# A change to a kernel

A Trainium2 kernel in raw Bass. Each change is traced through the code before it is run; then its result is given, and at the end why.

## The inputs

From the reference program:

~~~python
D_MODEL = 1024
BATCH = 1
SEQ = 1024
DEPTH = 2
DEC_BATCH = 8
DEC_SEQ = 8
PAST_LEN = 1024
PAGE_SIZE = 128
N_META = 16
N_MIXERS = 2
N_POOL_LAYERS = (DEPTH + 1) // 2
N_MLA_LAYERS = DEPTH // 2
POOL_WINDOWS = (2, 4, 8, 16)
N_POOL_GROUPS = len(POOL_WINDOWS)
POOL_GROUP = D_MODEL // N_POOL_GROUPS
POOL_STATE = max(POOL_WINDOWS) - 1
N_HEADS = 8
QK_NOPE = 128
QK_ROPE = 64
V_HEAD = 128
Q_LORA = D_MODEL // 2
KV_LORA = D_MODEL // 4
KV_ROW = KV_LORA + QK_ROPE
ROPE_THETA = 10000.0
SOFTMAX_SCALE = (QK_NOPE + QK_ROPE) ** -0.5
Q_BLOCK = 128
D_FF = -(-(8 * D_MODEL) // (3 * 256)) * 256
ALPHA = (2 * DEPTH) ** 0.25
BETA = (8 * DEPTH) ** -0.25
LN_EPS = 1e-5
RMS_EPS = 1e-6
NEG_INF = -1e30
kernel_name = "hybrid_pool_mla_deepnorm_step"
~~~

The reference program's inputs, by name, type and shape:

~~~text
x_prompt: float32 [1, 1024, 1024]
x_sample: float32 [8, 8, 1024]
state_pool_l0: float32 [8, 15, 1024]
cache_mla_l1: float32 [80, 128, 320]
state_pool_l2: float32 [8, 15, 1024]
cache_mla_l3: float32 [80, 128, 320]
page_table: int32 [8, 8]
meta_tokens: float32 [16, 1024]
pool_w: float32 [1, 4, 256, 256]
pool_scale: float32 [1, 1024]
mla_w_dq: float32 [1, 1024, 512]
mla_g_q: float32 [1, 512]
mla_w_uq: float32 [1, 512, 8, 192]
mla_w_dkv: float32 [1, 1024, 320]
mla_g_kv: float32 [1, 256]
mla_w_uk: float32 [1, 256, 8, 128]
mla_w_uv: float32 [1, 256, 8, 128]
mla_w_o: float32 [1, 1024, 1024]
ffn_w_gate: float32 [2, 1024, 2816]
ffn_w_up: float32 [2, 1024, 2816]
ffn_w_down: float32 [2, 2816, 1024]
ln_g: float32 [2, 2, 1024]
ln_b: float32 [2, 2, 1024]
~~~

## The kernel

This version passes the check below. Parts that the changes do not touch are left out, as marked.

~~~python
from contextlib import ExitStack
import concourse.bass as bass
from concourse import mybir
F32 = mybir.dt.float32
F32R = mybir.dt.float32r
BF16 = mybir.dt.bfloat16
I32 = mybir.dt.int32
ALU = mybir.AluOpType
ACT = mybir.ActivationFunctionType
AX_X = mybir.AxisListType.X
AX_XY = mybir.AxisListType.XY
P = 128
D = 1024
DC = D // P
SEQ = 1024
META = 16
NSEQ = 8
NEW = 8
NS = NSEQ * NEW
PAST = 1024
PAGE = 128
NPAGE = PAST // PAGE
KEYS = SEQ + META
TOK = KEYS + NS
NT = 9
# ... lines 26 to 30 left out
H = 8
NOPE = 128
ROPE = 64
HALF = ROPE // 2
VH = 128
QL = 512
QC = QL // P
KVL = 256
KC = KVL // P
ROW = KVL + ROPE
# ... lines 41 to 56 left out
BANKS = 4
SHARE_FIRST = [(1, 1, 0)] * 4 + [(0, 1, 0)] * 3 + [(0, 0, 0)] * 2
SHARE_ODD = [(0, 1, 1), (0, 2, 1), (1, 1, 1), (0, 1, 1), (0, 2, 2), (1, 2, 1), (1, 2, 1), (1, 1, 1), (0, 1, 1)]
# ... lines 60 to 65 stand in the diff
def cols(t):
    return slice(t * P, t * P + rows(t))
def hybrid_trunk(nc, a):
    ctx = ExitStack()
    with ctx:
        BASE = 16512
        def place(name, shape, dt, offset):
            return nc.alloc_sbuf_tensor_at(name, shape, dt, offset=BASE + offset)
        def run_of(start, *specs):
            made, at = [], start
            for name, shape, dt in specs:
                made.append(place(name, shape, dt, at))
                n = 2 if dt == BF16 else 4
                for k in shape[1:]:
                    n *= k
                at += (n + 31) // 32 * 32
            assert at + BASE <= 229368, (specs[-1][0], at)
            return made, at
        def sem(name):
            return ctx.enter_context(nc.semaphore(name))
        (XR, XH, XL, GB, RAWG, RAWD, OT8, IDF, IDB, MASK, MASK8, COS, SIN, BNS, MV, SD, RS, NM, EPS, EPR,
         PTAB), FREE = run_of(
            0,
# ... lines 89 to 95 stand in the diff
            ("EPS", [P, 1], F32), ("EPR", [P, 1], F32), ("PTAB", [1, NSEQ * NPAGE], I32))
        XH_AT = NT * D * 4
        XL_AT = XH_AT + DC * TOK * 4
        (WGH, WGL, WDH, WDL), FFN_H = run_of(
# ... lines 100 to 106 left out
        (PW, PLT, ST, BC, BP, BM, B8, BS, PSC, CST), _ = run_of(
            FFN_H,
            ("PW", [P, NG, 2, GC], F32), ("PLT", [P, 2, DC, P], F32), ("ST", [P, D], F32),
            ("BC", [P, NG, P], F32), ("BP", [P, NG, P], F32), ("BM", [P, NG, P], F32),
            ("B8", [P, NG, TAIL], F32), ("BS", [P, NG, TAIL], F32), ("PSC", [P, NG, GC], F32),
            ("CST", [P, P + NEW], F32))
        (WKH, WKL, WDH2, WDL2), _ = run_of(
            FFN_END, ("WKH", [P, DC, ROW], F32R), ("WKL", [P, DC, ROW], F32R),
            ("WDH2", [P, D], F32R), ("WDL2", [P, D], F32R))
# ... lines 116 to 122 left out
        MT = place("MT", [P, DC, TOK], F32, XH_AT)
# ... lines 124 to 130 left out
        (QLT, QPS), FREE2 = run_of(
            FREE, ("QLT", [P, KC, NSEQ, H, NEW], F32),
            ("QPS", [ROPE, NSEQ, H, NEW], F32))
        (QR, QT1, QT2, QO), _ = run_of(
            FREE2, ("QR", [P, 2, H, 2, HALF], F32),
            ("QT1", [P, H, 2, HALF], F32), ("QT2", [P, H, 2, HALF], F32), ("QO", [P, 2, H, 2, HALF], F32))
        (QTH, KTH, VT, PR, PTS, ORW, WUQ, WUK, WUV, WOP, KRH, KRL, MX, SM, RI), _ = run_of(
            FREE2,
            ("QTH", [P, 2, TOK], F32R), ("KTH", [P, 2, KEYS], F32R), ("VT", [P, NCH, 2, VH], F32),
            ("PR", [P, 2, NCH * P], F32), ("PTS", [P, 2, NCH, P], F32), ("ORW", [P, 2, VH], F32),
# ... lines 141 to 155 stand in the diff
        ps = ctx.enter_context(nc.psum_tensor("ps", [P, 8, 512], F32))
        def start_at_one(eng, *sems):
            for x in sems:
                eng.sem_inc(x, 1)
        def slot(s):
            return (s + 1) % 3
        def bank2(b, r, n=1024):
            return ps[0:r, b:b + 2, :].rearrange("p a b -> p (a b)")[:, 0:n]
        s_in = [sem(f"s_x{t}") for t in range(NT)]
        s_band, s_cst, s_pw, s_cast, s_scaled = sem("s_band"), sem("s_cst"), sem("s_pw"), sem("s_cast"), sem("s_scaled")
        s_pool, s_pla, s_pld, s_pmm = sem("s_pool"), sem("s_pla"), sem("s_pld"), sem("s_pmm")
        s_row = [sem(f"s_row{k}") for k in range(4)]
        s_gb, s_bs, s_mv, s_sd, s_rs, s_xn, s_lp, s_lv, s_xr, s_tr, s_xh, s_xl = [sem(n) for n in (
            "s_gb", "s_bs", "s_mv", "s_sd", "s_rs", "s_xn", "s_lp", "s_lv", "s_xr", "s_tr", "s_xh", "s_xl")]
        s_out, s_eps, s_past_pe, s_past_dve = sem("s_out"), sem("s_eps"), sem("s_past_pe"), sem("s_past_dve")
        s_y = sem("s_y")
        f_raw, f_rawd = [sem(f"f_raw{l}") for l in (0, 1)], [sem(f"f_rawd{l}") for l in (0, 1)]
        f_ghi, f_glo = [sem(f"f_ghi{l}") for l in (0, 1)], [sem(f"f_glo{l}") for l in (0, 1)]
        f_dhi, f_dlo = [sem(f"f_dhi{l}") for l in (0, 1)], [sem(f"f_dlo{l}") for l in (0, 1)]
        f_gmm, f_umm = [sem(f"f_gmm{l}") for l in (0, 1)], [sem(f"f_umm{l}") for l in (0, 1)]
        f_sil, f_hf = [sem(f"f_sil{l}") for l in (0, 1)], [sem(f"f_hf{l}") for l in (0, 1)]
        f_hh, f_hl = [sem(f"f_hh{l}") for l in (0, 1)], [sem(f"f_hl{l}") for l in (0, 1)]
        f_dmm = [sem(f"f_dmm{l}") for l in (0, 1)]
        m_wl, m_whi, m_wlo, m_g = sem("m_wl"), sem("m_whi"), sem("m_wlo"), sem("m_g")
        m_row = [sem("m_row0"), sem("m_row1")]
        m_kmm, m_qmm, m_cp, m_sq, m_sd, m_ri = (sem("m_kmm"), sem("m_qmm"), sem("m_cp"), sem("m_sq"),
                                                sem("m_sd"), sem("m_ri"))
        m_nrm, m_rt, m_ro, m_dup, m_tr, m_eva, m_evd = (sem("m_nrm"), sem("m_rt"), sem("m_ro"), sem("m_dup"),
                                                        sem("m_tr"), sem("m_eva"), sem("m_evd"))
        q_w, q_mm, q_cp, q_rt, q_ro, q_tr, q_ev, q_t8, q_e8 = [sem(n) for n in (
            "q_w", "q_mm", "q_cp", "q_rt", "q_ro", "q_tr", "q_ev", "q_t8", "q_e8")]
        h_w, h_wo = [sem("h_w0"), sem("h_w1")], [sem("h_wo0"), sem("h_wo1")]
        h_fill, h_fa, h_fd, h_qh, h_ql, h_kr, h_init, h_z = [sem(n) for n in (
            "h_fill", "h_fa", "h_fd", "h_qh", "h_ql", "h_kr", "h_init", "h_z")]
        h_s, h_mx, h_ex, h_sm, h_ri, h_t, h_ta, h_td, h_pv, h_oe, h_to, h_te = [sem(n) for n in (
            "h_s", "h_mx", "h_ex", "h_sm", "h_ri", "h_t", "h_ta", "h_td", "h_pv", "h_oe", "h_to",
            "h_te")]
        c_pg, c_nr = [sem(f"c_pg{b}") for b in range(3)], [sem(f"c_nr{b}") for b in range(3)]
        c_tt, c_tm = sem("c_tt"), sem("c_tm")
# ... lines 195 to 202 stand in the diff
        EXTRA = 6
        ORDER = ((7, 8, 6, 0, 5, 1, 4, 2, 3), (0, 7, 8, 6, 3, 5, 1, 4, 2))
        NQ = len(ORDER[0])
        UNITS = [(h, q) for h in range(H) for q in ORDER[h % 2]]
        NU = len(UNITS)
# ... lines 208 to 255 left out
        SIDE = projection(0)
# ... lines 257 to 276 left out
        NSIDE = len(SIDE)
        SIDE_ACT = [f for f, (kind, h, k) in enumerate(SIDE) if kind in "qktl" or (kind, k) == ("v", 1)]
        SIDE_DVE = [f for f, (kind, h, k) in enumerate(SIDE) if kind in "qko" or (kind, k % 2) == ("v", 0)]
# ... lines 280 to 292 left out
        def evacuate_side(eng, copy, f, low):
# ... lines 294 to 297 left out
            eng.wait_ge(h_fill, f + 1)
            if kind in "qk":
                high, low_part = (QTH, QTL) if kind == "q" else (KTH, KTL)
# ... lines 301 to 304 left out
                eng.wait_ge(h_fa, act_sides(f))
# ... lines 306 to 316 left out
            t, half = k // 2, slice(512 * (k % 2), 512 * (k % 2) + 512)
            if h > 0:
                eng.wait_ge(h_fd, dve_sides(SIDE.index(("o", h - 1, k))))
            return eng.tensor_tensor(XR[:, t, half], XR[:, t, half], src, ALU.add)
        def evacuate_probabilities(eng, copy, u, k, g):
            eng.wait_ge(h_t, k + 1)
            if u >= 2:
                eng.wait_ge(h_pv, u - 1)
            return copy(PTS[:, u % 2, g[0]:g[0] + len(g), :],
                        ps[:, 4 + k % 2, 0:len(g) * P].rearrange("p (m n) -> p m n", n=P))
        def evacuate_pages(eng, copy, s, k):
            eng.wait_ge(c_x, 6 * s + k + 1)
# ... lines 329 to 335 stand in the diff
            own = [u for u in range(t + 1) if (u in ln_vector(k)) == (t in ln_vector(k))]
            if t in ln_vector(k):
# ... lines 338 to 346 left out
        def ln_deviation(act, k, t, r, m):
            act.wait_ge(s_mv, NT * k + t + 1)
            act.activation(SD[0:r, m:m + 1], MV[0:r, m, 1:2], ACT.Sqrt, bias=EPS[0:r, :]).then_inc(s_sd, 1)
        def ln_rows(act, k, t, r, m):
            act.wait_ge(s_rs, 2 * (NT * k + t + 1))
            row = XR[0:r, bass.ds(t, 1), :].rearrange("p o n -> p (o n)")
            act.activation(row, row, ACT.Identity, bias=NM[0:r, m:m + 1], scale=RS[0:r, m:m + 1]).then_inc(s_xn, 1)
# ... lines 354 to 375 left out
        def _(sp):
# ... lines 377 to 381 left out
            for t in range(NT - 1):
# ... lines 383 to 386 left out
                                 ).then_inc(s_pw, 16)
                if t == 2:
# ... lines 389 to 395 stand in the diff
                                 ).then_inc(s_cst, 16)
                    sp.dma_start(COS[:], a["c_cos"]).then_inc(s_cst, 16)
                    sp.dma_start(SIN[:], a["c_sin"]).then_inc(s_cst, 16)
            sp.dma_start(PTAB[:], a["page_table"].rearrange("(o s) n -> o (s n)", o=1)).then_inc(c_pt, 16)
            sp.dma_start(a["o_pool_prompt"][0], a["x_prompt"][0, SEQ - STATE:SEQ, :]).then_inc(s_out, 16)
            sp.dma_start(a["o_pool_sample"][:, 0:STATE - NEW, :], a["state_pool_l0"][:, NEW:STATE, :]
                         ).then_inc(s_out, 16)
            sp.dma_start(a["o_pool_sample"][:, STATE - NEW:STATE, :], a["x_sample"]).then_inc(s_out, 16)
# ... lines 404 to 411 left out
            def load_down(l, n):
                sp.dma_start(RAWD[:], a["ffn_w_down"][l][bass.ds(n * P, P), :]).then_inc(f_rawd[l], 16)
# ... lines 414 to 439 left out
            for t in range(NT):
# ... lines 441 to 445 left out
                else:
                    sp.dma_start(a["o_mla_prompt"][0, 0:META, :], KVR[0:META, t % 2, 0:ROW]).then_inc(m_row[t % 2], 16)
                    sp.dma_start(a["o_mla_sample"].rearrange("s t r -> (s t) r"),
                                 KVR[META:TAIL, t % 2, 0:ROW]).then_inc(m_row[t % 2], 16)
            sp.wait_ge(m_kmm, NT)
            def head_weights(h):
                if h >= 2:
                    sp.wait_ge(h_fill, SIDE.index(("l", h - 2, 0)) + 1)
# ... lines 454 to 460 left out
            def output_weights(h):
                if h >= 2:
                    sp.wait_ge(h_fill, SIDE.index(("o", h - 2, 2 * NT - 3)) + 1)
                sp.dma_start(WOP[:, h % 2, :], a["mla_w_o"][0, h * VH:(h + 1) * VH, :]).then_inc(h_wo[h % 2], 16)
# ... lines 465 to 474 left out
            sp.wait_ge(h_pv, NU)
            sp.wait_ge(c_pt, 16)
            def load_sequence(s, b, used=None):
                pages = [sp.value_load(PTAB[0:1, bass.ds(s * NPAGE + k, 1)], min_val=0,
                                       max_val=a["cache_mla_l1"].shape[0] - 1) for k in range(NPAGE)]
                if used is not None:
                    sp.wait_ge(c_pv, 1 + used)
# ... lines 482 to 496 stand in the diff
            ffn_loads(1)
            for t in range(NT):
# ... lines 499 to 508 left out
        def _(pe):
# ... lines 510 to 514 left out
            def passed():
                pe.sem_inc(s_past_pe, 1)
# ... lines 517 to 592 left out
            def down_tile(l, n, even, t):
# ... lines 594 to 598 left out
                for half in (0, 1):
                    ds = slice(half * 512, half * 512 + 512)
# ... lines 601 to 603 left out
            def last_down(l, t):
# ... lines 605 to 608 left out
                for half in (0, 1):
                    ds = slice(half * 512, half * 512 + 512)
# ... lines 611 to 718 left out
            def side(f):
# ... lines 720 to 752 left out
                else:
# ... lines 754 to 756 left out
                    t, half = k // 2, slice(512 * (k % 2), 512 * (k % 2) + 512)
                    ins = pe.matmul(ps[:, b, :], OT[:, s, cols(t)], WOP[:, s, half], start=True, stop=True)
                ins.then_inc(h_fill, 1)
            def score_piece(u, bank, lo, hi):
# ... lines 761 to 764 left out
                ks = slice(lo, hi)
# ... lines 766 to 802 left out
            def values(u):
# ... lines 804 to 814 left out
                ins.then_inc(h_pv, 1)
# ... lines 816 to 838 left out
            out_transpose(NU - 1)
            for f in LAST_SIDE:
                side(f)
            pe.wait_ge(h_fa, len(SIDE_ACT))
# ... lines 843 to 934 stand in the diff
            for h in range(H):
                for c in range(KC):
                    ins = pe.matmul(ps[:, 0, h * NS:(h + 1) * NS], WUVA[:, c, h, :],
                                    OLT[:, c, h].rearrange("p s t -> p (s t)"), start=(c == 0), stop=(c == KC - 1))
            ins.then_inc(c_oo, 1)
            for t in (0, 1):
                ln_transposes(2, t)
            pe.wait_ge(c_ov, 1)
# ... lines 943 to 947 left out
            ins.then_inc(c_wm, 1)
# ... lines 949 to 951 left out
        def _(act):
# ... lines 953 to 1098 left out
            def exponentials(u):
# ... lines 1100 to 1110 left out
                if last:
                    act.activation(PR[0:r, u % 2, n - 256:n], ps[0:r, EXTRA, 0:256], ACT.Exp,
                                   bias=MX[0:r, m, 2:3], accum_out=SM[0:r, m, 1:2]).then_inc(h_ex, 1)
            def output_rows(u):
                m, r = u % (2 * NQ), unit_q(UNITS[u][1])[1]
                act.wait_ge(h_pv, u + 1)
                act.wait_ge(h_ri, u + 1)
                copy(ORW[0:r, u % 2, :], ps[0:r, 3, 0:VH], RI[0:r, m:m + 1]).then_inc(h_oe, 1)
# ... lines 1119 to 1122 left out
            for u in range(NU):
# ... lines 1124 to 1132 left out
                    side_act(f)
                output_rows(u)
                for f in PLAN[u][2]:
# ... lines 1136 to 1190 stand in the diff
            norm_rows([NSEQ - 1], [slot(NSEQ - 1)])
            swiglu(1)
        @block.vector
        def _(dve):
            start_at_one(dve, c_xd, c_tt, c_ot)
# ... lines 1196 to 1198 left out
            def ln_statistics(k, t, r, m):
                if k > 0 or t > 0:
                    dve.wait_ge(s_mv, NT * k + t)
                for half in (0, 1):
                    dve.bn_stats(BNS[0:r, half, :],
                                 XR[0:r, bass.ds(t, 1), 512 * half:512 * half + 512].rearrange("p o n -> p (o n)")
                                 ).then_inc(s_bs, 1)
                dve.wait_ge(s_bs, 2 * (NT * k + t + 1))
                if k == 2 and r == P:
                    dve.sem_inc(s_past_dve, 1)
                dve.bn_aggr(MV[0:r, m, :], BNS[0:r]).then_inc(s_mv, 1)
            def ln_scales(k, t, r, m):
                one = slice(m, m + 1)
                dve.wait_ge(s_sd, NT * k + t + 1)
                dve.reciprocal(RS[0:r, one], SD[0:r, one]).then_inc(s_rs, 1)
                dve.wait_ge(s_rs, 2 * (NT * k + t) + 1)
                dve.tensor_scalar(NM[0:r, one], MV[0:r, m, 0:1], RS[0:r, one], -1.0, ALU.mult, ALU.mult
                                  ).then_inc(s_rs, 1)
            def ln_gain(k, t):
                r = rows(t)
                first = sum(len(ln_vector(j)) for j in range(k)) + ln_vector(k).index(t)
# ... lines 1220 to 1222 left out
                dve.wait_ge(s_lv, 2 * first + 1)
                dve.tensor_tensor(XR[0:r, t, :], XR[0:r, t, :], GB[0:r, 1, :], ALU.add).then_inc(s_lv, 1)
# ... lines 1225 to 1248 left out
            def pool_add(t):
                r = rows(t)
                dve.wait_ge(s_pmm, t + 1)
                dve.scalar_tensor_tensor(XR[0:r, t, :], XR[0:r, t, :], ALPHA, bank2(4, r), ALU.mult,
                                         ALU.add).then_inc(s_row[0], 1)
# ... lines 1254 to 1264 left out
                    pool_rows(t + 1)
                ln_step(0, t, lambda u: dve.wait_ge(s_row[0], u + 1), pool_add)
# ... lines 1267 to 1273 stand in the diff
                hi, lo = (WKH, WKL) if j < 2 else (WQH, WQL)
                dve.tensor_tensor(lo[:, part, :],
                                  RAWG[:].rearrange("p a b c -> p (a b c)")[:, 0:4 * LATENT_W[j][1]].rearrange(
                                      "p (c n) -> p c n", c=4),
                                  hi[:, part, :].bitcast(F32), ALU.subtract).then_inc(m_wlo, 1)
# ... lines 1279 to 1293 left out
            def down_add(l, n, even, t):
                r = rows(t)
                w = (NT * (0 if even else 1) + t) % 2
                for half in (0, 1):
                    ds = slice(half * 512, half * 512 + 512)
                    dve.wait_ge(f_dmm[l], 1 + 2 * NT * n + 2 * t + half + 1)
                    dve.wait_ge(s_row[2 * l + 1], 2 * NT * n + 2 * t + half + 1)
# ... lines 1301 to 1364 left out
            def copy(out, in_, scale=1.0):
                if scale == 1.0:
                    return dve.tensor_copy(out, in_)
                return dve.tensor_scalar(out, in_, scale, None, ALU.mult)
# ... lines 1369 to 1420 left out
            output_columns(NU - 1)
            for f in LAST_SIDE:
                side_dve(f)
# ... lines 1424 to 1431 stand in the diff
                dve.wait_ge(c_ex, 1 + 2 * s + 2)
# ... lines 1433 to 1472 stand in the diff
            ln_scales(2, NSEQ - 1, P, slot(NSEQ - 1))
            dve.wait_ge(c_oo, 1)
            dve.tensor_copy(OT8[:, :, META:TAIL], ps[:, 0, :].rearrange("p (h n) -> p h n", h=H)).then_inc(c_ov, 1)
            dve.wait_ge(c_wm, 1)
# ... lines 1477 to 1488 left out
        def _(pool):
            def ln_pool(k, tiles=range(NT)):
                own = [t for t in range(NT) if t not in ln_vector(k)]
                before = sum(NT - len(ln_vector(j)) for j in range(k))
                pool.wait_ge(s_gb, 32 * (k + 1))
                for n, t in enumerate(own):
                    if t not in tiles:
                        continue
                    row = XR[0:rows(t), t, :]
                    pool.wait_ge(s_xn, NT * k + t + 1)
                    pool.tensor_tensor(row, row, GB[0:rows(t), 0, :], ALU.mult).then_inc(s_lp, 1)
                    pool.wait_ge(s_lp, 2 * (before + n) + 1)
                    pool.tensor_tensor(row, row, GB[0:rows(t), 1, :], ALU.add).then_inc(s_lp, 1)
# ... lines 1502 to 1539 left out
            for t in range(NT):
                r = rows(t)
                pool.wait_ge(m_ro, 2 * t + 2)
                pool.tensor_copy(KVR[0:r, t % 2, ROW:ROW + ROPE], KVR[0:r, t % 2, KVL:ROW]).then_inc(m_dup, 1)
            def rope_queries(h, half):
# ... lines 1545 to 1547 left out
                pool.wait_ge(h_qh, 2 * h + half)
                pool.tensor_copy(QRS[ROPE * half:ROPE * half + ROPE, h % 2, :], QPT[at:at + ROPE, h // 2, :]
                                 ).then_inc(h_qh, 1)
            def rope_queries_low(h):
                at = ROPE * (h % 2)
                pool.wait_ge(h_qh, 2 * (h + 1))
                pool.tensor_tensor(QRS[at:at + ROPE, h % 2, :], QPT[at:at + ROPE, h // 2, :],
                                   QRS[at:at + ROPE, h % 2, :].bitcast(F32), ALU.subtract).then_inc(h_ql, 1)
# ... lines 1556 to 1560 left out
            pool.wait_ge(h_fill, 1)
# ... lines 1562 to 1565 left out
            for u in range(NU):
# ... lines 1567 to 1571 left out
                if h < H and step in ROPE_AFTER[:2]:
                    pool.wait_ge(h_z, u + 1)
                    rope_queries(h, ROPE_AFTER.index(step))
                    pool.wait_ge(h_qh, 2 * h + ROPE_AFTER.index(step) + 1)
                if h < H and step == ROPE_AFTER[2]:
# ... lines 1577 to 1583 stand in the diff
_IN = ["x_prompt", "x_sample", "state_pool_l0", "cache_mla_l1", "page_table", "meta_tokens", "pool_w", "pool_scale",
       "mla_w_dq", "mla_g_q", "mla_w_uq", "mla_w_dkv", "mla_g_kv", "mla_w_uk", "mla_w_uv", "mla_w_o", "ffn_w_gate",
       "ffn_w_up", "ffn_w_down", "ln_g", "ln_b"]
_OUT = [("o_y_prompt", (1, SEQ, D)), ("o_y_sample", (NSEQ, NEW, D)), ("o_pool_prompt", (1, STATE, D)),
        ("o_pool_sample", (NSEQ, STATE, D)), ("o_mla_prompt", (1, KEYS, ROW)), ("o_mla_sample", (NSEQ, NEW, ROW))]
def shape_constants():
# ... lines 1590 to 1594 left out
    for g, w in enumerate(WINDOWS):
# ... lines 1596 to 1602 left out
        for s in range(NSEQ):
            for t in range(NEW):
                col = META + s * NEW + t
                for e in range(STATE + t - w + 1, STATE + t + 1):
                    if e < STATE:
                        state[s * STATE + e, g, col] = f(1) / f(w)
                    else:
                        tail[META + s * NEW + e - STATE, g, col] = f(1) / f(w)
                tail[col, g, col] -= 1
    pos = np.zeros((P, NT), f)
    for t in range(NT - 1):
        pos[:, t] = META + t * P + np.arange(P)
    pos[0:META, NT - 1] = np.arange(META)
# ... lines 1616 to 1622 stand in the diff
        "c_mask_new": np.where(key > tok, f(-1e30), f(0)).astype(f),
        "c_cos": np.cos(ang).astype(f), "c_sin": np.sin(ang).astype(f),
    }
def kernel(**inputs):
    import numpy as np
# ... lines 1628 to 1640 left out
~~~

## The check

Each version is built for the chip and then run in the instruction-level simulator with its race detector on. The run must end, and the outputs must be finite and agree with the reference within bounds. A version can fail by a data race, a semaphore race, a deadlock, NaN or inf, wrong values, a read of memory that it has not written, or a refusal by the build. The simulator fills memory that was never written with NaN and refuses most reads of bytes that still belong to an earlier tile.

## Change 1, to the kernel above

~~~diff
--- before.py
+++ after.py
@@ -60,6 +60,7 @@
 SHARE_EVEN = [(0, 2, 1)] + [(1, 1, 1)] * 8
 SHARE_LAST = [(0, 0, 0)] + [(0, 1, 1)] * 8
 ROPE_AFTER = (2, 4, 6)
+POOL_TILES = ((0,), (), (), (1,), (2,), (3,), (4, 5, 6, 7))
 LATENT_W = (("mla_w_dkv", ROW), ("mla_w_dkv", ROW), ("mla_w_dq", QL), ("mla_w_dq", QL))
 def rows(t):
     return P if t < NT - 1 else TAIL
@@ -89,7 +90,7 @@
             ("XR", [P, NT, D], F32), ("XH", [P, DC, TOK], F32R), ("XL", [P, DC, TOK], F32R),
             ("GB", [P, 2, D], F32),
             ("RAWG", [P, 2, DC, P], F32), ("RAWD", [P, D], F32), ("OT8", [P, H, TAIL], F32),
-            ("IDF", [P, P], F32), ("IDB", [P, P], BF16), ("MASK", [P, P], BF16), ("MASK8", [NS, NEW], BF16),
+            ("IDF", [P, P], F32), ("IDB", [P, P], BF16), ("MASK", [P, P], BF16), ("MASK8", [P, NEW], BF16),
             ("COS", [P, NT, HALF], F32), ("SIN", [P, NT, HALF], F32),
             ("BNS", [P, 2, 6], F32), ("MV", [P, NT, 2], F32), ("SD", [P, NT], F32), ("RS", [P, NT], F32),
             ("NM", [P, NT], F32),
@@ -141,15 +142,20 @@
             ("WUQ", [P, 2, QC, NOPE], F32), ("WUK", [P, KC, 2, NOPE], F32), ("WUV", [P, KC, 2, VH], F32),
             ("WOP", [P, 2, D], F32), ("KRH", [P, KEYS], F32R), ("KRL", [P, KEYS], F32R),
             ("MX", [P, 18, 3], F32), ("SM", [P, 18, 3], F32), ("RI", [P, 18], F32))
-        (CR, NR, CT, CPT, PS, PST, OS, OLT, QLS, QPQ, KNEW, SMX, SSM, SRI, WUVA), _ = run_of(
+        (CR, NR, NRH, CH, PS, OS, OLT, QLS, QPQ, KNEW, SMX, SSM, SRI), _ = run_of(
             FREE2,
-            ("CR", [P, 3, NPAGE, ROW], F32), ("NR", [NEW, 3, KVL], F32),
-            ("CT", [P, KC, PAST], F32), ("CPT", [ROPE, PAST], F32),
-            ("PS", [NS, PAST + NEW], F32), ("PST", [P, NPAGE + 1, NS], F32), ("OS", [NS, KVL], F32),
+            ("CR", [P, 3, NPAGE, ROW], F32), ("NR", [P, 3, KVL], F32), ("NRH", [P, 2, KVL], F32R),
+            ("CH", [P, 2, NPAGE, KVL], F32R), ("PS", [P, (NPAGE + 1) * P], F32), ("OS", [P, KVL], F32),
             ("OLT", [P, KC, H, NSEQ, NEW], F32),
-            ("QLS", [P, 3, KC, NS], F32), ("QPQ", [ROPE, 3, NS], F32), ("KNEW", [P, 3, KC + 1, NEW], F32),
-            ("SMX", [NS, 3, 3], F32), ("SSM", [NS, 3, 3], F32), ("SRI", [NS, 3], F32),
-            ("WUVA", [P, KC, H, VH], F32))
+            ("QLS", [P, 3, KC, 2 * NS], F32), ("QPQ", [P, 3, 2 * NS], F32), ("KNEW", [P, KC + 1, NS], F32),
+            ("SMX", [P, 3, 3], F32), ("SSM", [P, 3, 3], F32), ("SRI", [P, 3], F32))
+        CRL = place("CRL", [P, 3, NPAGE, ROW], F32R, FREE2)
+        NRL = place("NRL", [P, 3, KVL], F32R, FREE2 + 3 * NPAGE * ROW * 4)
+        (CT, CPT, PST), ROOM = run_of(
+            XH_AT, ("CT", [P, KC, PAST], F32), ("CPT", [P, PAST], F32), ("PST", [P, NPAGE + 1, 2 * NS], F32R))
+        assert ROOM <= XH_AT + QC * TOK * 4
+        WUVA = place("WUVA", [P, KC, H, VH], F32, XH_AT + QC * TOK * 4)
+        IIF = place("IIF", [P, NS], F32, XH_AT + QC * TOK * 4 + KC * H * VH * 4)
         assert FREE + 2 * 2 * DC * P * 4 <= FREE2 + NPAGE * ROW * 4
         WOA = place("WOA", [P, H, D], F32, XL_AT)
         WQPE = RAWG[:].rearrange("p a b c -> p (a b c)").rearrange("p (c h e) -> p c h e", c=QC, h=H)
@@ -195,8 +201,8 @@
         c_pt, c_w, c_wo, c_qs, c_x, c_xa, c_xd, c_s, c_mx, c_ex, c_sm, c_ri = [sem(n) for n in (
             "c_pt", "c_w", "c_wo", "c_qs", "c_x", "c_xa", "c_xd", "c_s", "c_mx",
             "c_ex", "c_sm", "c_ri")]
-        c_t, c_pv, c_oe, c_to, c_ot, c_ov, c_oo, c_wm = [sem(n) for n in (
-            "c_t", "c_pv", "c_oe", "c_to", "c_ot", "c_ov", "c_oo", "c_wm")]
+        c_t, c_pv, c_oe, c_to, c_ot, c_ov, c_oo, c_wm, c_z, c_nh, c_nl, c_kn, c_ii = [sem(n) for n in (
+            "c_t", "c_pv", "c_oe", "c_to", "c_ot", "c_ov", "c_oo", "c_wm", "c_z", "c_nh", "c_nl", "c_kn", "c_ii")]
         def load_gain_bias(sp, k):
             sp.dma_start(GB[:, 0, :], a["ln_g"][k // 2, k % 2, :].partition_broadcast(P)).then_inc(s_gb, 16)
             sp.dma_start(GB[:, 1, :], a["ln_b"][k // 2, k % 2, :].partition_broadcast(P)).then_inc(s_gb, 16)
@@ -329,7 +335,7 @@
             c, ks = k % 3, slice(512 * (k // 3), 512 * (k // 3) + 512)
             if c < 2:
                 return copy(CT[:, c, ks], ps[:, k % 2, :])
-            return copy(CPT[:, ks], ps[0:ROPE, k % 2, :])
+            return copy(CPT[:, ks], ps[:, k % 2, :])
         def ln_vector(k):
             return LN_VECTOR[k]
         def wait_normed(eng, k, t):
@@ -389,7 +395,7 @@
                     load_gain_bias(sp, 0)
                     sp.dma_start(IDF[:], a["c_ident"]).then_inc(s_cst, 16)
                     sp.dma_start(CST[:, 0:P], a["c_mask"]).then_inc(s_cst, 16)
-                    sp.dma_start(CST[0:NS, P:P + NEW], a["c_mask_new"]).then_inc(s_cst, 16)
+                    sp.dma_start(CST[:, P:P + NEW], a["c_mask_new"]).then_inc(s_cst, 16)
                     sp.dma_start(B8[0:TAIL], a["c_band_tail"]).then_inc(s_cst, 16)
                     sp.dma_start(BS[0:NSEQ * STATE], a["c_band_state"]).then_inc(s_cst, 16)
                     sp.dma_start(ST[0:NSEQ * STATE], a["state_pool_l0"].rearrange("s r d -> (s r) d")
@@ -482,15 +488,17 @@
                 for k, page in enumerate(pages):
                     sp.dma_start(CR[:, b, k, :], a["cache_mla_l1"][bass.ds(page, 1)].rearrange("o r n -> (o r) n")
                                  ).then_inc(c_pg[b], 16)
-                sp.dma_start(NR[:, b, :], a["o_mla_sample"][bass.ds(s, 1), :, 0:KVL].rearrange("o t r -> (o t) r")
+                if s == 0:
+                    sp.wait_ge(c_z, 4)
+                sp.dma_start(NR[0:NEW, b, :], a["o_mla_sample"][s, :, 0:KVL]
                              ).then_inc(c_nr[b], 16)
             for s in (0, 1):
                 load_sequence(s, slot(s))
             sp.wait_ge(h_fill, NSIDE)
             load_gain_bias(sp, 2)
-            with sp.Fori(0, 2) as j:
-                for k in (2, 3, 4):
-                    load_sequence(3 * j + k, slot(k), 3 * j + k - 2)
+            for s in range(2, NSEQ):
+                load_sequence(s, slot(s), s - 2)
+            sp.wait_ge(c_kn, 1)
             sp.dma_start(WUVA.rearrange("p c h v -> p c (h v)"),
                          a["mla_w_uv"][0].rearrange("(c p) h v -> p c (h v)", p=P)).then_inc(c_w, 16)
             sp.dma_start(WOA[:], a["mla_w_o"][0].rearrange("(h v) n -> v h n", v=VH)).then_inc(c_wo, 16)
@@ -843,92 +851,89 @@
             pe.wait_ge(h_fd, len(SIDE_DVE))
             def page_unit(s, k, b):
                 c, half = k % 3, k // 3
+                first = c * P if c < KC else ROW - P
                 pe.wait_ge(c_xa if k % 2 == 0 else c_xd, 1 + 3 * s + k // 2)
-                if c == 2:
-                    passed()
-                w = P if c < 2 else ROPE
                 for m in range(4):
-                    ins = pe.transpose(ps[0:w, k % 2, m * P:(m + 1) * P],
-                                       CR[:, b, 4 * half + m, c * P:c * P + w], IDF[:])
+                    ins = pe.transpose(ps[:, k % 2, m * P:(m + 1) * P],
+                                       CR[:, b, 4 * half + m, first:first + P], IDF[:])
                 ins.then_inc(c_x, 1)
             def sample_scores(s, half, b):
                 ks = slice(512 * half, 512 * half + 512)
                 if half == 0:
                     pe.wait_ge(c_xa, 1 + 3 * s + 2)
                     pe.wait_ge(c_xd, 1 + 3 * s + 1)
-                    pe.wait_ge(c_qs, 3 * s + 3)
+                    pe.wait_ge(c_qs, 2 * s + 2)
                     pe.wait_ge(c_ex, 1 + 2 * s)
                 else:
                     pe.wait_ge(c_xa, 1 + 3 * s + 3)
                     pe.wait_ge(c_xd, 1 + 3 * s + 3)
                 for c in range(KC):
-                    pe.matmul(ps[0:NS, 2 + half, :], QLS[:, b, c, :], CT[:, c, ks], start=(c == 0), stop=False)
-                pe.matmul(ps[0:NS, 2 + half, :], QPQ[:, b, :], CPT[:, ks], start=False, stop=True)
+                    pe.matmul(ps[:, 2 + half, :], QLS[:, b, c, :], CT[:, c, ks], start=(c == 0), stop=False)
+                pe.matmul(ps[:, 2 + half, :], QPQ[:, b, :], CPT[:, ks], start=False, stop=True)
                 if half == 1:
+                    new = slice(s * NEW, s * NEW + NEW)
+                    if s == 0:
+                        pe.wait_ge(c_kn, 1)
                     for c in range(KC):
-                        pe.matmul(ps[0:NS, 4, 0:NEW], QLS[:, b, c, :], KNEW[:, b, c, :], start=(c == 0), stop=False)
-                    pe.matmul(ps[0:NS, 4, 0:NEW], QPQ[:, b, :], KNEW[0:ROPE, b, KC, :], start=False, stop=False)
-                    pe.matmul(ps[0:NS, 4, 0:NEW], IDB[0:NS, 0:NS], MASK8[:], start=False, stop=True
-                              ).then_inc(c_s, 1)
+                        pe.matmul(ps[:, 7, 0:NEW], QLS[:, b, c, :], KNEW[:, c, new], start=(c == 0), stop=False)
+                    pe.matmul(ps[:, 7, 0:NEW], QPQ[:, b, :], KNEW[:, KC, new], start=False, stop=False)
+                    pe.matmul(ps[:, 7, 0:NEW], IDB[:], MASK8[:], start=False, stop=True).then_inc(c_s, 1)
             def probability_transposes(s):
                 pe.wait_ge(c_ex, 1 + 2 * s + 2)
-                pe.wait_ge(c_tm, 1 + s)
+                pe.wait_ge(c_tt, 1 + 2 * s)
                 pe.wait_ge(c_ot, 1 + s)
-                passed()
                 for k in range(NPAGE):
-                    pe.transpose(ps[:, 5, k * NS:(k + 1) * NS], PS[:, k * P:(k + 1) * P], IDF[0:NS, 0:NS])
-                pe.transpose(ps[0:NEW, 7, 2 * NS:3 * NS], PS[:, PAST:PAST + NEW], IDF[0:NS, 0:NS]).then_inc(c_t, 1)
-            def sample_outputs(s, b, turn, between=None):
-                pe.wait_ge(c_tm, 1 + s + 1)
-                pe.wait_ge(c_tt, 1 + s + 1)
-                pe.wait_ge(c_nr[b], 16 * turn)
+                    pe.transpose(ps[:, 4 + k // 4, k % 4 * P:(k % 4 + 1) * P], PS[:, k * P:(k + 1) * P], IDF[:])
+                pe.transpose(ps[:, 6, 3 * P:4 * P], PS[:, PAST:PAST + P], IDF[:]).then_inc(c_t, 1)
+            def sample_outputs(s, b, between=None):
+                pe.wait_ge(c_tt, 1 + 2 * s + 2)
                 pe.wait_ge(c_oe, 1 + s)
-                for k in range(NPAGE):
-                    pe.matmul(ps[0:NS, 6, 0:KVL], PST[:, k, :], CR[:, b, k, 0:KVL], start=(k == 0), stop=False)
+                for k in range(NPAGE + 1):
+                    if k in (0, NPAGE // 2, NPAGE):
+                        pe.wait_ge(c_nl, 3 * s + 2 * k // NPAGE + 1)
+                    high = CH[:, s % 2, k, :] if k < NPAGE else NRH[:, s % 2, :]
+                    low = CRL[:, b, k, 0:KVL] if k < NPAGE else NRL[:, b, :]
+                    pe.matmul(ps[:, 6, 0:KVL], PST[:, k, :], high, start=(k == 0), stop=False)
+                    ins = pe.matmul(ps[:, 6, 0:KVL], PST[:, k, :], low, start=False, stop=(k == NPAGE))
                     if between is not None and k in (1, 4):
                         between(3 + k // 3)
-                pe.matmul(ps[0:NS, 6, 0:KVL], PST[0:NEW, NPAGE, :], NR[:, b, :], start=False, stop=True
-                          ).then_inc(c_pv, 1)
+                ins.then_inc(c_pv, 1)
             def sample_out_transposes(s):
                 pe.wait_ge(c_oe, 1 + s + 1)
-                pe.wait_ge(c_ot, 1 + s)
-                passed()
+                if s == 0:
+                    pe.wait_ge(c_ii, 1)
                 for c in range(KC):
-                    ins = pe.transpose(ps[:, 7, c * NS:(c + 1) * NS], OS[:, c * P:(c + 1) * P], IDF[0:NS, 0:NS])
+                    ins = pe.matmul(ps[:, 6, KVL + c * NS:KVL + (c + 1) * NS], OS[:, c * P:(c + 1) * P], IIF[:],
+                                    start=True, stop=True)
                 ins.then_inc(c_to, 1)
-            def buffer_turn(j, k):
-                return j + 1 + (k - slot(k) + 1) // 3 if slot(k) else j + (k + 1) // 3
-            def sample_step(j, k):
-                s = 3 * j + k
-                first = isinstance(s, int) and s == 0
-                sample_scores(s, 1, slot(k))
-                if not first:
+            def buffer_turn(s):
+                return s // 3 + 1 if slot(s) else (s + 1) // 3
+            def sample_step(s):
+                sample_scores(s, 1, slot(s))
+                if s > 0:
                     probability_transposes(s - 1)
-                pe.wait_ge(c_pg[slot(k + 1)], 16 * NPAGE * buffer_turn(j, k + 1))
+                pe.wait_ge(c_pg[slot(s + 1)], 16 * NPAGE * buffer_turn(s + 1))
                 for unit in (0, 1, 2):
-                    page_unit(s + 1, unit, slot(k + 1))
-                if first:
+                    page_unit(s + 1, unit, slot(s + 1))
+                if s == 0:
                     for unit in (3, 4):
                         page_unit(1, unit, slot(1))
                 else:
-                    sample_outputs(s - 1, slot(k + 2), buffer_turn(j, k - 1),
-                                   lambda unit: page_unit(s + 1, unit, slot(k + 1)))
-                page_unit(s + 1, 5, slot(k + 1))
-                sample_scores(s + 1, 0, slot(k + 1))
-                if not first:
+                    sample_outputs(s - 1, slot(s - 1), lambda unit: page_unit(s + 1, unit, slot(s + 1)))
+                page_unit(s + 1, 5, slot(s + 1))
+                sample_scores(s + 1, 0, slot(s + 1))
+                if s > 0:
                     sample_out_transposes(s - 1)
             pe.wait_ge(c_pg[slot(0)], 16 * NPAGE)
             for unit in range(6):
                 page_unit(0, unit, slot(0))
             sample_scores(0, 0, slot(0))
-            sample_step(0, 0)
-            with pe.Fori(0, 2) as j:
-                for k in (1, 2, 3):
-                    sample_step(j, k)
+            for s in range(NSEQ - 1):
+                sample_step(s)
             sample_scores(NSEQ - 1, 1, slot(NSEQ - 1))
             for s in (NSEQ - 2, NSEQ - 1):
                 probability_transposes(s)
-                sample_outputs(s, slot(s), buffer_turn(0, s))
+                sample_outputs(s, slot(s))
                 sample_out_transposes(s)
             pe.wait_ge(c_ot, 1 + NSEQ)
             pe.wait_ge(c_w, 16)
@@ -1136,55 +1141,74 @@
                     side_act(f)
             act.wait_ge(h_fill, NSIDE)
             def sample_queries(s, b):
-                act.wait_ge(h_fa, len(SIDE_ACT))
-                act.wait_ge(h_fd, len(SIDE_DVE))
-                copy(QLS[:, b], QLT[:, :, bass.ds(s, 1)].rearrange("p c o h t -> p c (o h t)")).then_inc(c_qs, 1)
-                copy(KNEW[:, b], MT[:, 4:7, bass.ds(KEYS + s * NEW, NEW)]).then_inc(c_qs, 1)
-                copy(QPQ[:, b, :], QPS[:, bass.ds(s, 1)].rearrange("p o h t -> p (o h t)")).then_inc(c_qs, 1)
+                if s == 0:
+                    act.wait_ge(c_z, 4)
+                copy(QLS[:, b].rearrange("p c (a n) -> p c a n", a=2),
+                     QLT[:, :, s].rearrange("p c h t -> p c (h t)").rearrange("p c (a n) -> p c a n", a=1
+                     ).to_broadcast([P, KC, 2, NS])).then_inc(c_qs, 1)
+                copy(QPQ[ROPE:P, b, :].rearrange("p (a n) -> p a n", a=2),
+                     QPS[:, s].rearrange("p h t -> p (h t)").rearrange("p (a n) -> p a n", a=1
+                     ).to_broadcast([ROPE, 2, NS])).then_inc(c_qs, 1)
+            def latents_high(s, half, b):
+                if half == 0:
+                    act.wait_ge(c_pg[b], 16 * NPAGE * (s // 3 + 1 if b else (s + 1) // 3))
+                    if s >= 2:
+                        act.wait_ge(c_pv, s)
+                ks = slice(4 * half, 4 * half + 4)
+                copy(CH[:, s % 2, ks, :], CR[:, b, ks, 0:KVL]).then_inc(c_nh, 1)
+                if half == 1:
+                    act.wait_ge(c_nr[b], 16 * (s // 3 + 1 if b else (s + 1) // 3))
+                    copy(NRH[0:NEW, s % 2, :], NR[0:NEW, b, :]).then_inc(c_nh, 1)
             def sample_probabilities(s, b):
                 act.wait_ge(c_mx, 3 * s + 3)
-                act.activation(PS[:, 0:PAST], bank2(2, NS), ACT.Exp, bias=SMX[:, b, 2:3],
+                act.activation(PS[:, 0:PAST], bank2(2, P), ACT.Exp, bias=SMX[:, b, 2:3],
                                accum_out=SSM[:, b, 0:1]).then_inc(c_ex, 1)
-                act.activation(PS[:, PAST:PAST + NEW], ps[0:NS, 4, 0:NEW], ACT.Exp, bias=SMX[:, b, 2:3],
+                act.activation(PS[:, PAST:PAST + NEW], ps[:, 7, 0:NEW], ACT.Exp, bias=SMX[:, b, 2:3],
                                accum_out=SSM[:, b, 1:2]).then_inc(c_ex, 1)
             def transposed_probabilities(s):
                 act.wait_ge(c_t, s + 1)
-                copy(PST[:, 0:NPAGE, :].rearrange("p k n -> p (k n)"), ps[:, 5, :]).then_inc(c_tm, 1)
+                copy(PST[:, 0:NPAGE, 0:NS], ps[:, 4:6, :].rearrange("p a (k n) -> p (a k) n", n=P)[:, :, 0:NS]
+                     ).then_inc(c_tm, 1)
+                copy(PST[:, NPAGE, 0:NS], ps[:, 6, 3 * P:3 * P + NS]).then_inc(c_tm, 1)
             def sample_rows(s, b):
                 act.wait_ge(c_pv, 1 + s + 1)
                 act.wait_ge(c_ri, s + 1)
-                copy(OS[:], ps[0:NS, 6, 0:KVL], SRI[:, b:b + 1]).then_inc(c_oe, 1)
-            def sample_step(j, k):
-                s = 3 * j + k
-                first = isinstance(s, int) and s == 0
-                if not first:
-                    sample_queries(s + 1, slot(k + 1))
+                copy(OS[:], ps[:, 6, 0:KVL], SRI[:, b:b + 1]).then_inc(c_oe, 1)
+            def sample_step(s):
+                if s > 0:
+                    sample_queries(s + 1, slot(s + 1))
                     transposed_probabilities(s - 1)
                 evacuate_pages(act, copy, s + 1, 0).then_inc(c_xa, 1)
                 evacuate_pages(act, copy, s + 1, 2).then_inc(c_xa, 1)
-                sample_probabilities(s, slot(k))
+                latents_high(s, 0, slot(s))
+                sample_probabilities(s, slot(s))
                 evacuate_pages(act, copy, s + 1, 4).then_inc(c_xa, 1)
-                if not first:
-                    sample_rows(s - 1, slot(k - 1))
-                if k % 3 == 0:
-                    norm_rows([0] if first else [s - 2, s - 1, s], [slot(n) for n in ([0] if first else (1, 2, 3))])
+                if s > 0:
+                    sample_rows(s - 1, slot(s - 1))
+                latents_high(s, 1, slot(s))
+                if s % 3 == 0:
+                    norm_rows([0] if s == 0 else [s - 2, s - 1, s],
+                              [slot(n) for n in ([0] if s == 0 else (1, 2, 3))])
             def norm_rows(tiles, columns):
                 for t, m in zip(tiles, columns):
                     ln_deviation(act, 2, t, P, m)
                 for t, m in zip(tiles, columns):
                     ln_rows(act, 2, t, P, m)
+            act.wait_ge(h_fa, len(SIDE_ACT))
+            act.wait_ge(h_fd, len(SIDE_DVE))
+            copy(KNEW[:], MT[:, 4:7, KEYS:TOK]).then_inc(c_kn, 1)
             for k in (0, 2, 4):
                 evacuate_pages(act, copy, 0, k).then_inc(c_xa, 1)
             for s in (0, 1):
                 sample_queries(s, slot(s))
-            sample_step(0, 0)
-            with act.Fori(0, 2) as j:
-                for k in (1, 2, 3):
-                    sample_step(j, k)
+            for s in range(NSEQ - 1):
+                sample_step(s)
             for s in (NSEQ - 2, NSEQ - 1):
                 transposed_probabilities(s)
                 if s == NSEQ - 2:
+                    latents_high(NSEQ - 1, 0, slot(NSEQ - 1))
                     sample_probabilities(NSEQ - 1, slot(NSEQ - 1))
+                    latents_high(NSEQ - 1, 1, slot(NSEQ - 1))
                 sample_rows(s, slot(s))
                 if s == NSEQ - 2:
                     split_gate_up(1, 0)
@@ -1267,7 +1291,7 @@
             dve.wait_ge(s_cst, 16 * 8)
             dve.tensor_copy(IDB[:], IDF[:]).then_inc(s_cast, 1)
             dve.tensor_copy(MASK[:], CST[:, 0:P]).then_inc(s_cast, 1)
-            dve.tensor_copy(MASK8[:], CST[0:NS, P:P + NEW]).then_inc(s_cast, 1)
+            dve.tensor_copy(MASK8[:], CST[:, P:P + NEW]).then_inc(s_cast, 1)
             def latent_low(j):
                 dve.wait_ge(m_whi, j + 1)
                 part = slice(4 * (j % 2), 4 * (j % 2) + 4)
@@ -1424,8 +1448,8 @@
             dve.wait_ge(h_fill, NSIDE)
             def sample_maxima(s, b):
                 dve.wait_ge(c_s, s + 1)
-                dve.reduce_max(SMX[:, b, 0:1], bank2(2, NS), AX_X, negate=True).then_inc(c_mx, 1)
-                dve.reduce_max(SMX[:, b, 1:2], ps[0:NS, 4, 0:NEW], AX_X, negate=True).then_inc(c_mx, 1)
+                dve.reduce_max(SMX[:, b, 0:1], bank2(2, P), AX_X, negate=True).then_inc(c_mx, 1)
+                dve.reduce_max(SMX[:, b, 1:2], ps[:, 7, 0:NEW], AX_X, negate=True).then_inc(c_mx, 1)
                 dve.wait_ge(c_mx, 3 * s + 2)
                 dve.tensor_tensor(SMX[:, b, 2:3], SMX[:, b, 0:1], SMX[:, b, 1:2], ALU.min).then_inc(c_mx, 1)
             def sample_sums(s, b):
@@ -1433,40 +1457,43 @@
                 dve.tensor_tensor(SSM[:, b, 2:3], SSM[:, b, 0:1], SSM[:, b, 1:2], ALU.add).then_inc(c_sm, 1)
                 dve.wait_ge(c_sm, s + 1)
                 dve.reciprocal(SRI[:, b:b + 1], SSM[:, b, 2:3]).then_inc(c_ri, 1)
-            def new_probabilities(s):
-                dve.wait_ge(c_t, s + 1)
-                dve.tensor_copy(PST[0:NEW, NPAGE, :], ps[0:NEW, 7, 2 * NS:3 * NS]).then_inc(c_tt, 1)
+            def probabilities_low(s):
+                dve.wait_ge(c_tm, 1 + 2 * s + 1)
+                dve.tensor_tensor(PST[:, 0:NPAGE, NS:2 * NS],
+                                  ps[:, 4:6, :].rearrange("p a (k n) -> p (a k) n", n=P)[:, :, 0:NS],
+                                  PST[:, 0:NPAGE, 0:NS].bitcast(F32), ALU.subtract).then_inc(c_tt, 1)
+                dve.wait_ge(c_tm, 1 + 2 * s + 2)
+                dve.tensor_tensor(PST[:, NPAGE, NS:2 * NS], ps[:, 6, 3 * P:3 * P + NS],
+                                  PST[:, NPAGE, 0:NS].bitcast(F32), ALU.subtract).then_inc(c_tt, 1)
             def sample_columns(s):
                 dve.wait_ge(c_to, s + 1)
-                dve.tensor_copy(OLT[:, :, :, bass.ds(s, 1), :].rearrange("p c h o t -> p (c h) (o t)"),
-                                ps[:, 7, 0:KC * NS].rearrange("p (c t) -> p c t", t=NEW)).then_inc(c_ot, 1)
-            def sample_step(j, k):
-                s = 3 * j + k
-                first = isinstance(s, int) and s == 0
-                if not first:
-                    new_probabilities(s - 1)
+                dve.tensor_copy(OLT[:, :, :, s, :].rearrange("p c h t -> p (c h) t"),
+                                ps[:, 6, KVL:KVL + KC * NS].rearrange("p (c t) -> p c t", t=NEW)).then_inc(c_ot, 1)
+            def sample_step(s):
+                if s > 0:
+                    probabilities_low(s - 1)
                 evacuate_pages(dve, copy, s + 1, 1).then_inc(c_xd, 1)
-                sample_maxima(s, slot(k))
+                sample_maxima(s, slot(s))
                 evacuate_pages(dve, copy, s + 1, 3).then_inc(c_xd, 1)
-                sample_sums(s, slot(k))
+                sample_sums(s, slot(s))
                 evacuate_pages(dve, copy, s + 1, 5).then_inc(c_xd, 1)
-                ln_statistics(2, s, P, slot(k))
-                if not first:
+                ln_statistics(2, s, P, slot(s))
+                if s > 0:
                     sample_columns(s - 1)
-                if k % 3 == 0:
-                    for n in (range(1) if first else range(1, 4)):
-                        ln_scales(2, s - k + n, P, slot(n))
+                if s % 3 == 0:
+                    for t in ([0] if s == 0 else (s - 2, s - 1, s)):
+                        ln_scales(2, t, P, slot(t))
+            dve.wait_ge(c_kn, 1)
+            dve.tensor_tensor(IIF[:], IDF[:, 0:NS], IDF[:, NS:2 * NS], ALU.add).then_inc(c_ii, 1)
             dve.wait_ge(h_fd, len(SIDE_DVE))
             for k in (1, 3, 5):
                 evacuate_pages(dve, copy, 0, k).then_inc(c_xd, 1)
-            sample_step(0, 0)
-            with dve.Fori(0, 2) as j:
-                for k in (1, 2, 3):
-                    sample_step(j, k)
+            for s in range(NSEQ - 1):
+                sample_step(s)
             sample_maxima(NSEQ - 1, slot(NSEQ - 1))
             ln_statistics(2, NSEQ - 1, P, slot(NSEQ - 1))
             for s in (NSEQ - 2, NSEQ - 1):
-                new_probabilities(s)
+                probabilities_low(s)
                 if s == NSEQ - 2:
                     sample_sums(NSEQ - 1, slot(NSEQ - 1))
                 sample_columns(s)
@@ -1577,7 +1604,26 @@
                     pool.wait_ge(h_z, u + 1)
                     rope_queries_low(h)
                     pool.wait_ge(h_ql, h + 1)
-            ln_pool(2, range(NT - 1))
+            def latents_low(s, b):
+                pool.wait_ge(c_x, 6 * (s + 1))
+                for half in (0, 1):
+                    ks = slice(4 * half, 4 * half + 4)
+                    pool.wait_ge(c_nh, 3 * s + half + 1)
+                    pool.tensor_tensor(CRL[:, b, ks, 0:KVL], CR[:, b, ks, 0:KVL], CH[:, s % 2, ks, :].bitcast(F32),
+                                       ALU.subtract).then_inc(c_nl, 1)
+                pool.wait_ge(c_nh, 3 * s + 3)
+                pool.tensor_tensor(NRL[0:NEW, b, :], NR[0:NEW, b, :], NRH[0:NEW, s % 2, :].bitcast(F32),
+                                   ALU.subtract).then_inc(c_nl, 1)
+            pool.wait_ge(h_fill, NSIDE)
+            pool.wait_ge(h_pv, NU)
+            pool.memset(NRL[:].bitcast(F32), 0.0).then_inc(c_z, 1)
+            pool.memset(NRH[:].bitcast(F32), 0.0).then_inc(c_z, 1)
+            pool.memset(PS[:, PAST:PAST + P], 0.0).then_inc(c_z, 1)
+            pool.memset(QPQ[:], 0.0).then_inc(c_z, 1)
+            for s in range(NSEQ):
+                latents_low(s, slot(s))
+                if s > 0:
+                    ln_pool(2, POOL_TILES[s - 1])
             gate_up_low(1, 0)
             ln_pool(2, (NT - 1,))
             swiglu(1)
@@ -1616,7 +1662,7 @@
     pos[META:TAIL, NT - 1] = PAST + np.arange(NS) % NEW
     freq = (f(10000.0) ** (-np.arange(0, ROPE, 2, dtype=f) / f(ROPE))).astype(f)
     ang = (pos[:, :, None] * freq[None, None, :]).astype(f)
-    tok, key = np.arange(NS)[:, None] % NEW, np.arange(NEW)[None, :]
+    tok, key = np.arange(P)[:, None] % NEW, np.arange(NEW)[None, :]
     return {
         "c_band_cur": cur, "c_band_prev": prev, "c_band_meta": meta, "c_band_tail": tail, "c_band_state": state,
         "c_ident": np.eye(P, dtype=f), "c_mask": np.where(j > i, f(-1e30), f(0)).astype(f),
~~~

### Trace

1. Hunks in order.
 - `POOL_TILES` is added. `MASK8` becomes [P, NEW], the same bytes per partition.
 - The sample tiles are laid out again. `CRL`/`NRL` alias `CR`/`NR`; `CT`, `CPT`, `PST`, `WUVA` and `IIF` go over `XH`/`MT`.
 - New semaphores are c_z, c_nh, c_nl, c_kn and c_ii. `CPT` is evacuated on 128 partitions and the mask is widened.
 - SP: `NR` waits on c_z, the loop is unrolled, and `WUVA` waits on c_kn.
 - PE: 128-row operands, probabilities in banks 4, 5 and 6, new scores in bank 7, high/low value matmuls, and three `passed()` calls gone.
 - ACT: doubled queries, `latents_high`, two c_tm per sequence. DVE: `probabilities_low`, `IIF`. Pool: `latents_low`, memsets, LN spread out. Constants: `tok` over P.

2. Space from FREE2: CR 30720, NR to 33792, NRH to 35840, CH to 52224, PS to 56832, OS to 57856, OLT to 61952, QLS to 65024, QPQ to 66560, KNEW to 67328. The attention set already passes 70528, so nothing grows. NR begins at 3·8·320·4 = 30720, exactly `NRL`'s offset.

3. XH overlay: CT 8192 + CPT 4096 + PST 4608 = 16896, and QC·TOK·4 = 17664, so the assert holds. WUVA covers 17664..25856 and IIF 25856..26112. MT chunks 4..6 start at 17664. Does WUVA destroy the latents KNEW needs? `copy(KNEW[:], MT[:, 4:7, KEYS:TOK])` raises c_kn, and both SP (before WUVA) and DVE (before IIF) wait for it. PE's MT reads are behind `h_fill, NSIDE`. The later `ln_transposes(2, t)` follow PE's WUVA matmuls, so XH's new contents come after those reads.

4. Pool memsets touch NRL (old PR), NRH (PR/PTS), PS 56320..56832 (WOP) and QPQ 65024..66560 (KRH/KRL). Could attention still read these? `pool.wait_ge(h_pv, NU)` covers PR, PTS and scores; `h_fill, NSIDE` covers WOP. Matmuls complete in program order, as the Trainium skill's TensorE page states.

5. Does SP waiting `c_z, 4` inside load 0 block anyone? Pool needs only h_fill and h_pv, whose remaining PE work needs no later SP load. No cycle there.

6. Rope operand: unit 2 reads columns `ROW - P` = 192..319, so rope lands in partitions 64..127 with latents 192..255 below. `QPQ[ROPE:P]` holds the query and the memset zeros the rest. For new keys, MT chunk 6 should carry rope in its upper half: Pool copies `KVL:ROW` to `ROW:ROW+ROPE`, making 384 = 3·128 columns. The upper half is rope, and the lower is finite times 0. ACT waits c_z 4 before its first QPQ write.

7. Slots: s=0→1, 1→2, 2→0, 3→1, 7→2. The c_pg turns in `latents_high` are 1,1,1,2,2,2,3,3, matching the number of loads. Reloading slot(s) waits c_pv ≥ s-1. PE's s=0 output waits `c_oe, 1` and ACT waits `1 + s + 1`, so c_pv starts at 1 and s-1 means outputs(s-3) finished. CH[s % 2] waits c_pv ≥ s, outputs(s-2) finished. Both are right.

8. In-place low parts: does CRL overwrite CR before its other readers? `pool.wait_ge(c_x, 6 * (s + 1))` covers all transposes including columns 192..255, and c_nh 3s+half+1 covers ACT. PE waits c_nl 3s+1, 3s+2, 3s+3 at k = 0, 4, 8. NR's DMA touches rows 0..7 only, so rows 8..127 of NRL and NRH stay zero, as do PS columns 1032..1151.

9. PSUM bank 6 holds outputs 0..255, merged rows 256..383 and the new-probability transpose 384..511. Could two engines meet there? PE outputs wait c_tt 1+2s+2, after ACT's second copy and DVE's second subtraction. ACT reads after c_pv; PE's next write waits c_oe; DVE reads after c_to; the next transposes wait `c_ot, 1 + s`. While DVE subtracts from banks 4 and 5, ACT may read 6, a different bank. DVE enters 6 only after c_tm 1+2s+2. `start` flags never interrupt an open group in 6, since `between` uses banks 0 and 1.

10. Bank 7: the c_ex wait in `sample_scores(s, 0, b)` means the previous exponentials, hence the previous maxima, are over. Banks 2 and 3 share that wait.

11. PST: ACT rewrites it after c_t s+1. PE issues those transposes after outputs(s-1), so reads are over, and `c_tt, 1 + 2 * s` orders DVE's earlier low pass. c_tt starts at one; c_tm's start line is not printed, but PE's old `1 + s` waits match it.

12. Values: rows 0..63 are Phigh·(high+low), rows 64..127 are Plow·(high+low). SRI is duplicated since queries are doubled; `IIF` has ones at p and p+64 and sums the halves. `tok = arange(P) % NEW` matches the (h t) rows. DVE's subtraction has one PSUM input, which is legal; Pool touches only SBUF.

13. Deadlock trips.
 - Step 0: PE needs c_nl nowhere.
 - Step 3: outputs(2) needs latents_low(2), behind ln tile 0, which ACT normalises at the end of step 0.
 - Step 6: outputs(5) needs latents_low(5), behind tile 1, normalised at the end of step 3.
 - Tail: ACT's `latents_high(7, 0)` needs c_pv 7, outputs(5), in PE step 6. Outputs(7) need c_nl 24, which follows tile 3. Tiles 4..7 come after it. Every chain advances.

14. FFN weights: if WGH/WGL start at FREE, as the printed assert suggests, they cover CR slot 0, last used at s=5. ACT splits after sample_rows(6), and Pool's `gate_up_low` follows latents_low(7). No collision appears.

15. Removed waits: c_nr moved from PE to ACT, and PE inherits it through c_nl. `passed()` increments s_past_pe, and no printed line waits on it; the left-out lines cannot be judged. Fori clocks disappear with static indices.

16. Builder items: `NRL[:].bitcast(F32)` memset feeds an F32R matmul, and ACT writes partitions 64..127 from 0..63. The Trainium skill does not say how the builder tracks F32R producers. The zeros are exact, and both new offsets are quadrant starts. This stays a residual risk.

17. No fault was found. The riskiest access is Pool's in-place CRL write over CR; `pool.wait_ge(c_x, 6 * (s + 1))` together with the c_nh waits closes it. The forecast is a pass, with an unseen s_past_pe wait or the F32R memset as the main doubts.

Verdict before the run: it passes the check (chance of passing: 80 in 100).

### Result

The version passed the check. It also gave the right result on a Trainium2 chip.

## Why change 1 passed

A near version read memory that it had not written, or went out of bounds:

~~~text
RuntimeError: Attempt to read data for sbuf tensor NRL_145 (id: 102) accessed memory that's potentially conflicting with
  - NR_132 (line 74, 
~~~

From that version to this one:

~~~diff
--- before.py
+++ after.py
@@ -1617,5 +1617,5 @@
             pool.wait_ge(h_fill, NSIDE)
             pool.wait_ge(h_pv, NU)
-            pool.memset(NR[:], 0.0).then_inc(c_z, 1)
+            pool.memset(NRL[:].bitcast(F32), 0.0).then_inc(c_z, 1)
             pool.memset(NRH[:].bitcast(F32), 0.0).then_inc(c_z, 1)
             pool.memset(PS[:, PAST:PAST + P], 0.0).then_inc(c_z, 1)
~~~

The easiest place to break was the shared storage of `NR` and `NRL`. `NRL` is placed at `FREE2 + 3 * NPAGE * ROW * 4`, or 30720 bytes past `FREE2`, where `NR` starts.

The value matmul uses `NRL[:, b, :]` on all 128 partitions. `latents_low` writes only `NRL[0:NEW, b, :]`, and the DMA writes only `NR[0:NEW, b, :]`. Partitions 8 to 127 therefore get their contents from the memset alone, under whichever name it uses.

The near version used `pool.memset(NR[:], 0.0)`. Its run stopped on a read of `NRL` that was "potentially conflicting with" `NR`, so the refused bytes are likely partitions 8 to 127, still owned by `NR`. The printed message does not give the partitions or the reading instruction.

Here `pool.memset(NRL[:].bitcast(F32), 0.0)` gives those rows to `NRL`. The DMA then takes rows 0 to 7 as `NR`, after `sp.wait_ge(c_z, 4)`. `latents_low` reads them under that name and rewrites them as `NRL` before `c_nl` lets the matmul start.

The deciding rule comes from the stated check and the message: the simulator refuses most reads of bytes that still belong to an earlier tile. Both memsets put the same zeros at the same addresses, so the near version would likely be harmless on a chip (not run).

The trace in hindsight. The forecast was right. Step 8 came nearest: it found that the DMA touches rows 0 to 7 and that the rest "stay zero". It did not ask under which name those zeros were written, which is the near version's fault, and step 17 ranked the `CRL` write as riskiest instead. The pass settles step 16's doubt for the build and simulator: the bitcast memset of `NRL` is accepted as input to the F32R matmul. The right result on the chip covers this kernel there too. Step 11 rested on an unprinted start of `c_tm`, step 14 on a guessed FFN placement, and step 15 on unseen waits for `s_past_pe`. Step 2's 70528 also needs the unprinted `NCH`.

To carry over. When two names share the same bytes and a read covers more partitions than the per-step writes, check that the one-time fill of the remaining partitions is written under the name that is read.
